# A change to a kernel

A Trainium2 kernel in Tile. Each change is traced through the code before it is run; then its result is given, and at the end why.

## The inputs

From the reference program:

~~~python
D_MODEL = 2048
BATCH = 1
SEQ = 256
DEPTH = 1
HEAD_DIM = 128
N_HEADS_TOTAL = D_MODEL // HEAD_DIM
N_DIFF_HEADS = N_HEADS_TOTAL // 2
N_MOBA_HEADS = N_HEADS_TOTAL - N_DIFF_HEADS
DIFF_SUB = HEAD_DIM // 2
DIFF_W = N_DIFF_HEADS * HEAD_DIM
MOBA_W = N_MOBA_HEADS * HEAD_DIM
MIX_W = DIFF_W + MOBA_W
IN_COLS = 3 * DIFF_W + 3 * MOBA_W
ROPE_THETA = 500000.0
ROT_FRACTION = 4
MOBA_BLOCK = 256
MOBA_TOPK = 3
MOBA_Q_CHUNK = 32
DIFF_Q_CHUNK = 128
FFN_DIM = 5632
CONV_W = 3
LN_EPS = 1e-5
RMS_EPS = 1e-5
DEEPNORM_ALPHA = (2.0 * DEPTH) ** 0.25
DEEPNORM_BETA = (8.0 * DEPTH) ** -0.25
DIFF_SCALE = DIFF_SUB ** -0.5
MOBA_SCALE = HEAD_DIM ** -0.5
kernel_name = "hymba_diffattn_moba_convffn_deepnorm"
_drawn_inputs = setup_inputs
def setup_inputs(seed: int = 0) -> dict:
    key = jax.random.key(seed)
    ks = jax.random.split(key, 16)
    f32 = jnp.float32
    x = jax.random.normal(ks[0], (BATCH, SEQ, D_MODEL), f32)
    w_in = jax.random.normal(ks[1], (DEPTH, D_MODEL, IN_COLS), f32) * D_MODEL ** -0.5
    col_scale = np.ones((IN_COLS,), np.float32)
    col_scale[2 * DIFF_W:3 * DIFF_W] = DEEPNORM_BETA
    col_scale[3 * DIFF_W + 2 * MOBA_W:] = DEEPNORM_BETA
    w_in = w_in * jnp.asarray(col_scale)
    lambda_q1 = jax.random.normal(ks[2], (DEPTH, DIFF_SUB), f32) * 0.1
    lambda_k1 = jax.random.normal(ks[3], (DEPTH, DIFF_SUB), f32) * 0.1
    lambda_q2 = jax.random.normal(ks[4], (DEPTH, DIFF_SUB), f32) * 0.1
    lambda_k2 = jax.random.normal(ks[5], (DEPTH, DIFF_SUB), f32) * 0.1
    subln_g = 1.0 + 0.02 * jax.random.normal(ks[6], (DEPTH, HEAD_DIM), f32)
    w_out = jax.random.normal(ks[7], (DEPTH, MIX_W, D_MODEL), f32) * (MIX_W ** -0.5 * DEEPNORM_BETA)
    ln1_g = 1.0 + 0.02 * jax.random.normal(ks[8], (DEPTH, D_MODEL), f32)
    ln1_b = 0.02 * jax.random.normal(ks[9], (DEPTH, D_MODEL), f32)
    w_up = jax.random.normal(ks[10], (DEPTH, D_MODEL, 2 * FFN_DIM), f32) * (D_MODEL ** -0.5 * DEEPNORM_BETA)
    conv_w = jax.random.normal(ks[11], (DEPTH, CONV_W, FFN_DIM), f32) * CONV_W ** -0.5
    conv_b = 0.02 * jax.random.normal(ks[12], (DEPTH, FFN_DIM), f32)
    w_down = jax.random.normal(ks[13], (DEPTH, FFN_DIM, D_MODEL), f32) * (FFN_DIM ** -0.5 * DEEPNORM_BETA)
    ln2_g = 1.0 + 0.02 * jax.random.normal(ks[14], (DEPTH, D_MODEL), f32)
    ln2_b = 0.02 * jax.random.normal(ks[15], (DEPTH, D_MODEL), f32)
    return {"x": x, "w_in": w_in, "lambda_q1": lambda_q1, "lambda_k1": lambda_k1,
            "lambda_q2": lambda_q2, "lambda_k2": lambda_k2, "subln_g": subln_g,
            "w_out": w_out, "ln1_g": ln1_g, "ln1_b": ln1_b, "w_up": w_up,
            "conv_w": conv_w, "conv_b": conv_b, "w_down": w_down,
            "ln2_g": ln2_g, "ln2_b": ln2_b}
def setup_inputs(seed=0):
    import zlib
    import numpy as np
    out = dict(_drawn_inputs(seed))
    spreads = {}
    factors = {'lambda_k2': 6.342,
     'subln_g': 22.26,
     'ln1_g': 7.716,
     'ln1_b': 7.487,
     'conv_b': 8.0,
     'ln2_g': 7.737,
     'ln2_b': 7.666}
    for name, (base, spread) in spreads.items():
        noise = np.random.default_rng([zlib.crc32(name.encode()), seed]).standard_normal(out[name].shape)
        drawn = base * np.exp(spread * noise) if base else spread * noise
        out[name] = __import__('jax').numpy.asarray(drawn.astype(out[name].dtype))
    for name, factor in factors.items():
        out[name] = (out[name] * factor).astype(out[name].dtype)
    return out
~~~

## The kernel

This version passes the check below. Parts that the changes do not touch are left out, as marked.

~~~python
import math
from contextlib import ExitStack
import numpy as np
import concourse.bass as bass
import concourse.tile as tile
from concourse import mybir
from concourse.masks import make_identity
from concourse._compat import with_exitstack
F32 = mybir.dt.float32
F32R = mybir.dt.float32r
AF = mybir.ActivationFunctionType
ALU = mybir.AluOpType
P = 128
D = 2048
S = 256
HD = 128
NH = 16
NDIFF = 8
# ... lines 19 to 21 left out
FT = FFN // P
ROPE_THETA = 500000.0
LN_EPS = 1e-5
RMS_EPS = 1e-5
ALPHA = 2.0 ** 0.25
DIFF_SCALE = SUB ** -0.5
MOBA_SCALE = HD ** -0.5
LAM_INIT = 0.8 - 0.6 * math.exp(0.0)
MASKED = -3.0e38
C_G1, C_B1, C_W, C_CB, C_SG = 0, KT, 2 * KT, 2 * KT + 3 * FT, 2 * KT + 4 * FT
N_COLS = C_SG + 1
PAIRED = 2
WARM = 10
# ... lines 35 to 42 stand in the diff
def hymba_layer(ctx: ExitStack, tc: tile.TileContext, a: dict):
    nc = tc.nc
    PE, DVE, ACT, POOL, SP = nc.tensor, nc.vector, nc.scalar, nc.gpsimd, nc.sync
    def pool(name, bufs=1, space=None):
        kw = {} if space is None else {"space": space}
        return ctx.enter_context(tc.tile_pool(name=name, bufs=bufs, **kw))
    keep = pool("keep")
    splits = pool("splits", 6)
    work = pool("work", 2)
    psum = pool("psum", 1, bass.MemoryType.PSUM)
# ... lines 53 to 55 left out
    loaded, parts, waiting = {}, {}, {}
    stream = []
    for n in range(2):
        for p in range(VP):
            stream.append(("v", p, n, None))
    for h in range(NH):
        stream.append(("q", h, 0, a["w_qk"][h, 0]))
        stream.append(("k", h, 0, a["w_qk"][h, 1]))
    for half in range(2):
        for j in range(8):
            stream.append(("o", half, j, a["w_o"][half, j]))
    for f in range(FT):
        stream.append(("g", f, 0, a["w_u"][f, 0]))
# ... lines 69 to 75 stand in the diff
    first_o = next(i for i, s in enumerate(stream) if s[0] == "o")
    first_u = next(i for i, s in enumerate(stream) if s[0] == "g")
    first_d = next(i for i, s in enumerate(stream) if s[0] == "d")
    def pieces(i, half=None):
        cuts = [0, 2048] if half is None and stream[i][0] != "v" else [0, 1024, 2048]
        both = [(x, y) for x, y in zip(cuts, cuts[1:])]
        return [p for p in both if half is None or p[0] // 1024 == half]
    def rows_of(p, x, y):
        return 2 * p + x // 512, 2 * p + y // 512
    turn = [0, 1, 2, 3]
    def raw_tile(last=False):
        n = turn.pop(0)
        if not last:
            turn.append(n)
        return keep.tile([P, 2048], F32, name="raw", tag=f"raw{n}"), n
    def load_down(t, p, n):
        b = t.rearrange("p (b c) -> p b c", c=512)
        src = [a["w_d"][2 * p + k][:, n * 1024:(n + 1) * 1024].rearrange("p (b c) -> p b c", c=512) for k in range(2)]
        SP.dma_start(b[:, 0:4:3], src[0])
        SP.dma_start(b[:, 1:3], src[1])
    def load(i):
        if i >= NS or i in loaded or (i, 0) in parts:
# ... lines 98 to 106 left out
        if stream[i][0] == "d":
            load_down(t, *stream[i][1:3])
            return
        for x, y in pieces(i):
            if stream[i][0] == "v":
                _, p, n, _ = stream[i]
# ... lines 113 to 118 left out
    def by_dma(i, half):
        kind, h, _, _ = stream[i]
        return kind == "k" and h < NDIFF and half == 1
    def split(i, half, both=None):
# ... lines 123 to 125 left out
        if both is None:
            o = MOVE_AT if stream[i][0] in "vod" or i - first_u in (0, 1) else 0
            hi, lo = (splits.tile([P, 1088], F32R, name=n)[:, o:o + 1024] for n in ("hi", "lo"))
        else:
            hi, lo = both[:, half], both[:, 2 + half]
# ... lines 131 to 140 left out
        parts[i, half] = (hi, lo)
    def split_hi(i, half):
# ... lines 143 to 145 left out
        hi, lo = (splits.tile([P, 1088], F32R, name=n)[:, o:o + 1024] for n in ("hi", "lo"))
        t = loaded[i] if half == 0 else loaded.pop(i)
        ACT.activation(hi, t[:, half * 1024:half * 1024 + 1024], AF.Copy)
        parts[i, half] = (hi, lo)
        waiting[i, half] = t
    def split_lo(i, half):
        if (i, half) in waiting:
            hi, lo = parts[i, half]
            t = waiting.pop((i, half))
            DVE.tensor_tensor(lo, t[:, half * 1024:half * 1024 + 1024], hi.bitcast(F32), ALU.subtract)
    def split_first(i):
        t = loaded.pop(i)
        for c in range(2):
            parts[i, c] = tuple(splits.tile([P, 1088], F32R, name=n)[:, MOVE_AT:MOVE_AT + 1024] for n in ("hi", "lo"))
        for k in range(2):
            split_x(2 * i + k, 2 * i + k + 1)
            for c in range(2):
                hi, lo = (x[:, k * 512:k * 512 + 512] for x in parts[i, c])
                src = t[:, c * 1024 + k * 512:c * 1024 + k * 512 + 512]
                ACT.activation(hi, src, AF.Copy)
                DVE.tensor_tensor(lo, src, hi.bitcast(F32), ALU.subtract)
    def weights(i, x, w):
        hi, lo = parts[i, x // 1024]
# ... lines 169 to 185 left out
    def load_consts():
# ... lines 187 to 193 left out
        src = a["lams"]
# ... lines 195 to 198 left out
        half = keep.tile([P, 2], F32, name="half")
        POOL.memset(half, -0.5)
        cst["half"] = half
        cst["lam4"] = lam4
    def lambdas():
        vec, lam4 = cst["vec"], cst["lam4"]
        pr = keep.tile([P, 2, SUB], F32, name="pr", tag="sin_m")
        DVE.tensor_tensor(pr[:, 0], lam4[:, 0], lam4[:, 1], ALU.mult)
        DVE.tensor_tensor(pr[:, 1], lam4[:, 2], lam4[:, 3], ALU.mult)
        ls = keep.tile([P, 4], F32, name="ls")
        DVE.reduce_sum(ls[:, 0:2], pr, axis=mybir.AxisListType.X)
        ACT.activation(ls[:, 2:4], ls[:, 0:2], AF.Exp)
        nlam = keep.tile([P, 2], F32, name="nlam")
        DVE.tensor_tensor(nlam[:, 0:1], ls[:, 3:4], ls[:, 2:3], ALU.subtract)
        DVE.tensor_scalar(nlam[:, 1:2], nlam[:, 0:1], -LAM_INIT, None, op0=ALU.add)
        cst["nlam"] = nlam[:, 1:2]
        sg = keep.tile([P, 1], F32, name="sg")
# ... lines 216 to 219 left out
    def mm_feature(dst, i, t2):
        for k in range(KT):
            if k == KT // 2:
                middle(i)
            wh, wl = weights(i, k * P, P)
            mm(dst, wh, t2[:, k].rearrange("p j t -> p (j t)"), k == 0, False)
            mm(dst[:, 0:S], wl, t2[:, k, 0], False, k == KT - 1)
    def added(dst, src):
        ACT.activation(dst, src[:, S:2 * S], AF.Copy)
        DVE.tensor_tensor(dst, src[:, 0:S], dst, ALU.add)
    def mm_token(dst, i, x, ah, al, first, last):
        w = [weights(i, x + c * 512, 512) for c in range(len(dst))]
        for c, d in enumerate(dst):
            mm(d, ah, w[c][0], first, False)
        for c, d in enumerate(dst):
            mm(d, ah, w[c][1], False, False)
        for c, d in enumerate(dst):
            mm(d, al, w[c][0], False, last)
    heads = {}
    def head(j, h):
        if j not in heads:
            heads[j] = keep.tile([P, NH, S], F32R, name=("mh", "ml")[j], tag=("ma", "mb")[j])
        return heads[j][:, h]
    vals = keep.tile([P, 4, 2, 512], F32, name="val", tag="big")
    att = {}
    after = {}
# ... lines 246 to 251 stand in the diff
    def qk_bank(h, j):
        return bank[3 if h == j == 0 else (j + 1) % 2]
    def qk_out(h, j):
        if j == 0:
            att[h] = work.tile([P, 2, S], F32, name="m1")
        added(att[h][:, j], qk_bank(h, j))
    def rope(h):
        qk = att[h]
        if h < NDIFF:
# ... lines 261 to 266 left out
        sh = work.tile([P, 2, S], F32, name="sh", bufs=1)
        DVE.stream_shuffle(sh.rearrange("p j t -> p (j t)"), qk.rearrange("p j t -> p (j t)"), mask)
        DVE.tensor_tensor(qk, qk, c, ALU.mult)
        DVE.tensor_tensor(sh, sh, s, ALU.mult)
        DVE.tensor_tensor(qk, qk, sh, ALU.add)
    def products(h):
# ... lines 273 to 277 left out
        ks = [qk[j * r:(j + 1) * r, 1] for j in range(n)]
        for j in range(n):
            mm(SB[j][:, 0:P], qs[j][:, 0:P], ks[j][:, 0:P], True, True)
        for j in range(n):
            mm(SB[j][:, P:3 * P], qs[j][:, P:2 * P], ks[j], True, True)
    def scores(h):
        n = 2 if h < NDIFF else 1
        scale = DIFF_SCALE if h < NDIFF else MOBA_SCALE
        mx = work.tile([P, 4], F32, name="mx")
# ... lines 287 to 293 stand in the diff
                    e[:, o:o + w], sb[:, o:o + w], cst["mask"][:, 2 * P - w:], scale=1.0, scalar=MASKED,
                    op0=ALU.add, op1=ALU.max, accum_out=mx[:, 2 * j + t:2 * j + t + 1])
            es.append(e)
        DVE.tensor_scalar(nm[:, :2 * n], mx[:, :2 * n], -scale, None, op0=ALU.mult)
        att[h] = es, nm, scale
    def exps(h):
        es, nm, scale = att[h]
        n = len(es)
        sm = work.tile([P, 4], F32, name="sm")
        for j in range(n):
            for t, (o, w) in enumerate(((0, P), (P, 2 * P))):
                i = 2 * j + t
                ACT.activation(es[j][:, o:o + w], es[j][:, o:o + w], AF.Exp, bias=nm[:, i:i + 1], scale=scale,
                               accum_out=sm[:, i:i + 1])
        att[h] = es, sm
    def probs(h):
        es, sm = att[h]
        n = len(es)
        rs = work.tile([P, 4], F32, name="rs")
# ... lines 313 to 316 left out
        for t, (o, w) in enumerate(((0, P), (P, 2 * P))):
            if n == 2:
                DVE.tensor_scalar(es[1][:, o:o + w], es[1][:, o:o + w], rs[:, 2 + t:3 + t], None, op0=ALU.mult)
                DVE.scalar_tensor_tensor(p[:, o:o + w], p[:, o:o + w], rs[:, t:t + 1], es[1][:, o:o + w],
                                         op0=ALU.mult, op1=ALU.add)
# ... lines 322 to 328 left out
    def probs_out(h):
        pt = work.tile([P, 3 * P], F32, name="pt")
        ACT.activation(pt, TB[:, 0:3 * P], AF.Copy)
        att[h] = pt
    def mixed(h, scale):
        scale = cst["sg"] if scale else None
        src = OB[:, S:2 * S]
        hi, lo = head(0, h), head(1, h)
        if scale is None:
            ACT.activation(hi, src, AF.Copy)
            DVE.tensor_tensor(lo, src, hi.bitcast(F32), ALU.subtract)
# ... lines 340 to 342 left out
    def out_diff(h):
        pt, v = att[h], vals[:, h // 4]
# ... lines 345 to 348 left out
    def out_norm(h):
        on = work.tile([P, S], F32, name="on")
# ... lines 351 to 357 left out
        att[h] = on, rr
    def out_scaled(h):
        on, rr = att[h]
        for t in range(2):
            o = slice(t * P, (t + 1) * P)
            ACT.activation(on[:, o], OB[:, o], AF.Copy, scale=rr[:, t:t + 1])
        att[h] = on
    def out_diff_t(h):
        on = att.pop(h)
        for t in range(2):
            PE.transpose(OB[:, S + t * P:S + (t + 1) * P], on[:, t * P:(t + 1) * P], cst["ident"])
    def out_moba(h):
        pt, v = att.pop(h), vals[:, h // 4]
        c = slice((h % 4) * HD, (h % 4 + 1) * HD)
        mm(OB[:, S:2 * S], v[:, 0, c], pt[:, 0:S], True, False)
        mm(OB[:, S + P:2 * S], v[:, 1, c], pt[:, S:S + P], False, True)
    gb = {}
    stats = {}
    def load_gb(which, both):
        for j, n in enumerate(("g", "b")):
            t = both[:, j]
            src = a[f"ln{which}_{n}"]
            SP.dma_start(t, bass.AP(tensor=src.tensor, offset=src.offset, ap=[[0, P], [1, D]]))
            gb[n] = t
    def z_piece(t, c, src, ln, w=512, alpha=ALPHA):
        s = slice(c * w, (c + 1) * w)
        DVE.scalar_tensor_tensor(z[:, t, s], z[:, t, s], alpha, src, op0=ALU.mult, op1=ALU.add)
        if (ln, t) not in stats:
            stats[ln, t] = work.tile([P, D // w, 6], F32, name=f"st{w}")
        DVE.bn_stats(stats[ln, t][:, c], z[:, t, s])
    def ln_stats(t, ln):
        mv = work.tile([P, 2], F32, name="mv")
        ve = work.tile([P, 1], F32, name="ve")
        rstd = work.tile([P, 1], F32, name="rstd")
        DVE.bn_aggr(mv, stats[ln, t].rearrange("p c s -> p (c s)"))
        DVE.tensor_scalar(ve, mv[:, 1:2], LN_EPS, None, op0=ALU.add)
        POOL.tensor_tensor(rstd, ve, cst["half"][:, 0:1], ALU.pow)
        return mv, rstd
    kept = {}
    def act_ring():
        if "ring" not in kept:
            t = kept["ring"] = keep.tile([P, 4096], F32, name="ring", tag="mb")
            kept["raw"], kept["gb"] = t[:, 1536:3584], t[:, 3584:]
            kept["parts"], kept["sums"] = (dram.tile([PT - LATE, P, 4, S], F32R, name=n) for n in ("dparts", "dsums"))
        return kept["ring"][:, 0:1536].rearrange("p (n k t) -> p n k t", k=2, t=S)
    def act_pair(p):
# ... lines 404 to 410 stand in the diff
            return
        _, p, _, j = stream[i]
        if "back" not in kept:
            kept["back"] = keep.tile([P, 4, 4, S], F32R, name="back", tag="big")
        t = down_slot()[:, 14:].rearrange("p a (b t) -> p (a b) t", t=S) if i == NS - 1 else kept["back"][:, j % 4]
        POOL.dma_start(t, kept["parts"][p])
        for h in range(2):
            aparts[i, h] = t[:, 2 * h], t[:, 2 * h + 1]
        if seven(i):
            if "sback" not in kept:
                kept["sback"] = keep.tile([P, 2, 4, S], F32R, name="sback", tag="mb")
            t = kept["sback"][:, j % 2]
            POOL.dma_start(t, kept["sums"][p])
            sums[i] = [(t[:, 2 * h, k * P:(k + 1) * P], t[:, 2 * h + 1, k * P:(k + 1) * P]) for h in range(2)
                       for k in range(2)]
    def down_slot():
        if "slot" not in kept:
            kept["slot"] = keep.tile([P, 16, 512], F32R, name="slot", tag="t2")
        return kept["slot"]
    gates = {}
    def gate_in(f, g):
        vec = cst["vec"]
        gates[f] = work.tile([P, S], F32, name="gc", tag="on")
        ACT.activation(gates[f], g, AF.Identity, bias=vec[:, C_CB + f:C_CB + f + 1],
                       scale=vec[:, C_W + 2 * FT + f:C_W + 2 * FT + f + 1])
    def gate_taps(f, g):
        gc = gates[f]
        w = [cst["vec"][:, C_W + j * FT + f:C_W + j * FT + f + 1] for j in range(2)]
        DVE.scalar_tensor_tensor(gc[:, 1:], g[:, 0:S - 1], w[1], gc[:, 1:], op0=ALU.mult, op1=ALU.add)
        DVE.scalar_tensor_tensor(gc[:, 2:], g[:, 0:S - 2], w[0], gc[:, 2:], op0=ALU.mult, op1=ALU.add)
    def gate_out(f):
        ACT.activation(gates[f], gates[f], AF.Silu)
    def act_out(f, u):
        DVE.tensor_tensor(act_pair(f // 2)[:, f % 2], u, gates.pop(f), ALU.mult)
    aparts, sums = {}, {}
    sevens = [p for kind, p, n, j in stream if (kind, n) == ("d", 1) and j in SEVEN["d"][1]]
    def seven(i):
        kind, p, n, j = stream[i]
# ... lines 449 to 457 stand in the diff
        for j, (kind, q, _, _) in enumerate(stream):
            if kind == "d" and q == p:
                aparts[j, k] = (hi, lo)
    gap = []
    def act_sums(i):
        kind, p, _, _ = stream[i]
        if kind == "d":
            return
        x = [xraw[:, k * S:(k + 1) * S] for k in (2 * p + 1, 2 * p)]
        f = work.tile([P, 2, 2, P], F32, name="vf", tag="sh", bufs=1)
        f = [f[:, 0], f[:, 1]]
        a11, a21, a12, a22 = (x[k][:, t * P:(t + 1) * P] for k in range(2) for t in range(2))
        DVE.tensor_tensor(f[0][:, 0], a21, a11, ALU.subtract)
        DVE.tensor_tensor(f[0][:, 1], a22, a21, ALU.subtract)
        DVE.tensor_tensor(f[1][:, 0], f[0][:, 1], a11, ALU.add)
        DVE.tensor_tensor(f[1][:, 1], a12, f[1][:, 0], ALU.subtract)
        sums[i] = f
    def act_sums_split(i):
        if stream[i][0] == "d":
            return
        f = sums[i]
        out = []
        for j in range(2):
# ... lines 481 to 488 stand in the diff
        sums[i] = out
    blocks = {}
    def blocks_raw(i):
        kind, p, n, _ = stream[i]
        t = loaded[i].rearrange("p (b c) -> p b c", c=512)
        if kind == "d":
            slot = down_slot()
            hi, lo = slot[:, 0:7], slot[:, 7:14]
        else:
            lo = keep.tile([P, 7, 512], F32R, name="vlo", tag="ma")
            hi = keep.tile([P, 7, 512], F32R, name="vhi", tag="mb")
        b11, _, b22, b12 = ORDER[kind]
        f = [work.tile([P, 512], F32, name="tf", tag="m1") for _ in range(2)]
        blocks[i] = (hi, lo, f)
        if kind == "v":
            ACT.activation(lo[:, 0:3], t[:, 0:3], AF.Copy, scale=-1.0)
            POOL.dma_start(lo[:, 0:3], t[:, 0:3], accum_op=ALU.add)
        DVE.tensor_tensor(f[0], t[:, b11], t[:, b12], ALU.subtract)
        DVE.tensor_tensor(f[1], t[:, b12], t[:, b22], ALU.add)
        for j in range(2):
            ACT.activation(hi[:, 3 + j], f[j], AF.Copy)
        if kind == "v":
            ACT.activation(hi[:, 0:3], t[:, 0:3], AF.Copy)
    def blocks_lo(i, *js):
        hi, lo, f = blocks[i]
        for j in js:
            DVE.tensor_tensor(lo[:, 3 + j], f[j % 2 if j < 2 else 0], hi[:, 3 + j].bitcast(F32), ALU.subtract)
    def blocks_whole(i):
        if stream[i][0] == "d":
            hi, lo, _ = blocks[i]
            t = raws_of.pop(i).rearrange("p (b c) -> p b c", c=512)
            ACT.activation(hi[:, 0:3], t[:, 0:3], AF.Copy)
            DVE.tensor_tensor(lo[:, 0:3], t[:, 0:3], hi[:, 0:3].bitcast(F32), ALU.subtract)
    raws_of = {}
    def blocks_sum(i, j):
        t = loaded[i].rearrange("p (b c) -> p b c", c=512)
        f = blocks[i][2]
        _, b21, b22, _ = ORDER[stream[i][0]]
        DVE.tensor_tensor(f[0], t[:, b21 if j else b22], f[0], ALU.subtract)
        if j == 1:
            raws_of[i] = loaded.pop(i)
    def blocks_hi(i, j):
        hi, _, f = blocks[i]
        ACT.activation(hi[:, 5 + j], f[0], AF.Copy)
    CB = ((bank[0], bank[1]), (bank[2], bank[3]))
    MB = {1: bank[4], 5: bank[5], 6: bank[6], 7: bank[7]}
    counts, total = {}, {}
    def mm_count(key, dst, lhs, rhs):
        n = counts[key] = counts.get(key, 0) + 1
        if key in total:
            mm(dst, lhs, rhs, n == 1, n == total[key])
    def mm_three(key, dst, lhs, rhs):
        for x, y in ((0, 0), (0, 1), (1, 0)):
            mm_count(key, dst, lhs[x], rhs[y])
    def mm_d(i, t, cs, k):
        kind, _, n, _ = stream[i]
        ts = slice(t * P, (t + 1) * P)
        ah, al = (x[:, ts] for x in aparts[i, k])
        w = [weights(i, 1024 * c + 512 * k if kind == "v" else (1536 * c if k == 0 else 512 + 512 * c), 512) for c in cs]
        for lhs, j in ((ah, 0), (ah, 1), (al, 0)):
            for c, wc in zip(cs, w):
                mm_count((kind, n, t, c), CB[t][c], lhs, wc[j])
    def mm_pair(i, c, k):
        kind, _, n, _ = stream[i]
        ah, al = aparts[i, k]
        w = weights(i, 1024 * c + 512 * k, 512)
        for lhs, j in ((ah, 0), (al, 0), (ah, 1)):
            for t in range(2):
                mm_count((kind, n, t, c), CB[t][c], lhs[:, t * P:(t + 1) * P], w[j])
    def mm_seven(i, then={}):
        kind, _, n, _ = stream[i]
        hi, lo, _ = blocks.pop(i)
        s3, s1, s2, s4 = sums.pop(i)
        (h0, l0), (h1, l1) = (aparts[i, k] for k in ((0, 1) if kind == "d" else (1, 0)))
        a11, a12, a22 = (h0[:, 0:P], l0[:, 0:P]), (h1[:, 0:P], l1[:, 0:P]), (h1[:, P:], l1[:, P:])
        b11, b21, b22, _ = ORDER[kind]
        for m, lhs, b in ((5, s1, 3), (7, s3, 4), (6, s2, 5), (4, a22, 6), (1, a11, b11), (2, a12, b21), (3, s4, b22)):
            t, c = {2: (0, 0), 3: (0, 1), 4: (1, 0)}.get(m, (None, None))
            key, dst = ((kind, n, m), MB[m]) if t is None else ((kind, n, t, c), CB[t][c])
            if m == 4:
                middle(i)
            mm_three(key, dst, lhs, (hi[:, b], lo[:, b]))
# ... lines 571 to 597 stand in the diff
        DVE.tensor_tensor(side["t"][:, 1, j], f, side["t"][:, 0, j].bitcast(F32), ALU.subtract)
    def s_hi(j):
        ACT.activation(side["sh"][j], side["s"][j], AF.Copy)
    def s_lo(j):
        DVE.tensor_tensor(side["sl"][j], side["s"][j], side["sh"][j].bitcast(F32), ALU.subtract)
    def down_act_sums(p):
        x, f = act_pair(p), side["s"]
# ... lines 605 to 625 stand in the diff
            for t in range(2):
                for c in range(2):
# ... lines 628 to 633 stand in the diff
        load(i)
    for i in range(WARM):
        mm(bank[7], idle[:, 0:P], idle, True, True)
    for i in range(2):
        split_first(i)
        load(4 + i)
    split(2, 0)
    def begin(i):
        urgent(i)
        j = i + 2
# ... lines 644 to 646 left out
        elif j - 1 < NS and seven(j - 1):
# ... lines 648 to 659 left out
    def middle(i):
# ... lines 661 to 669 left out
        elif i + 3 < NS and not seven(i + 3):
            split(i + 3, 0)
        pending(i + 0.5)
    def urgent(i):
        for _, _, fn, args in sorted((x for x in after.get(i, ()) if x[0] < LATER), key=lambda x: x[:2]):
# ... lines 675 to 684 left out
    def v_shared(n):
# ... lines 686 to 688 left out
        for t, c, m in ((0, 1, 5), (1, 1, 5), (0, 0, 0), (None, None, 6), (0, 1, 0), (None, None, 7), (1, 0, 0), (1, 1, 0)):
            dst = u if t is None else v[t, c]
# ... lines 691 to 693 left out
    def run_v(i):
        _, p, n, _ = stream[i]
# ... lines 696 to 725 left out
    def run_a(i):
        kind, h, _, _ = stream[i]
# ... lines 728 to 767 left out
    def mm_o(i, kk, t):
        _, half, j, _ = stream[i]
# ... lines 770 to 773 left out
    def mm_o_columns(i, t, c):
        _, half, j, _ = stream[i]
# ... lines 776 to 820 left out
        hi = hh[:, 4 * c:4 * c + 4, ts]
# ... lines 822 to 824 left out
    def mm_first(t, c):
        ts = slice(t * P, (t + 1) * P)
        for kk in range(4):
            k = 4 * c + kk
            wh, wl = weights(first_u + k // 8, k % 8 * S, S)
            dst = bank[4 + t][:, 0:S]
# ... lines 831 to 891 left out
    split(first_u + 2, 0)
    split(first_u + 2, 1)
    load(first_u + 6)
# ... lines 895 to 897 left out
    for j in range(2):
        split(first_u + 3, j)
        done(first_u + j)
    load(first_u + 7)
    split(first_u + 4, 0)
    def load_piece(r):
        c, j = divmod(r, 2)
        src = a["ln1_g" if j == 0 else "ln1_b"]
        SP.dma_start(kept["gb"], bass.AP(tensor=src.tensor, offset=src.offset + c * 512, ap=[[0, P], [1, 512]]))
    def h_piece(r, t):
        c, j = divmod(r, 2)
        y = z[:, t, c * 512:(c + 1) * 512]
        if j == 0:
            DVE.scalar_tensor_tensor(y, y, ALPHA, kept["gb"], op0=ALU.mult, op1=ALU.mult)
        else:
            DVE.scalar_tensor_tensor(y, kept["gb"], ALPHA, y, op0=ALU.mult, op1=ALU.add)
    halves = {}
    def up_copy(i):
        t = work.tile([P, 2, S], F32, name="ub", tag="sh", bufs=1)
        ACT.activation(t.rearrange("p j t -> p (j t)"), up_bank(i), AF.Copy)
        halves[i] = t
    def up_bank(i):
        j = i - first_u
        return bank[j if j < 8 else 3]
    def up_sum(i):
        u = halves[i]
        DVE.tensor_tensor(u[:, 0], u[:, 0], u[:, 1], ALU.add)
        return u[:, 0]
    def up_products(i):
        dst = up_bank(i)
        for k in range(KT):
            if i == first_u + 2 and k == KT // 2:
                for t in range(2):
                    first_t(t)
# ... lines 932 to 941 stand in the diff
        if i == first_u + 3:
            gate_in(0, bank[0][:, 0:S])
            gate_taps(0, bank[0][:, 0:S])
        if i > first_u + 2:
# ... lines 946 to 963 stand in the diff
            gate_taps(f, u)
# ... lines 965 to 1012 stand in the diff
        if i == first_d - 1:
            split_act(first_d, 1)
            split_act(first_d + 1, 0)
        if i == first_u + 2:
            act_ring()
# ... lines 1018 to 1064 stand in the diff
        for j in range(512 // w):
            DVE.bn_stats(stats[2, t][:, c * 512 // w + j], z[:, t, c * 512 + j * w:c * 512 + (j + 1) * w])
    last = range(NS - PAIRED_END, NS)
    eps = work.tile([P, 1], F32, name="eps", tag="ss")
    root = work.tile([P, 1], F32, name="root", tag="ss")
    DVE.memset(eps, LN_EPS)
    ACT.activation(root, eps, AF.Sqrt)
    def mm_d_end(j):
        for i in last:
            for k in range(2):
                wh, wl = weights(i, 1536 - 512 * k + j * 256, 256)
                ah, al = (x[:, P:2 * P] for x in aparts[i, k])
                dst = MB[5 + j][:, 0:256]
                mm(dst, ah, wh, i == last[0] and k == 0, False)
                mm(dst, ah, wl, False, False)
                mm(dst, al, wh, False, i == last[-1] and k == 1)
    for part in range(2):
        at(first_d + LATE + part, shared_out, 0, part)
    for i in range(first_d, NS - PAIRED_END):
        begin(i)
        _, p, n, j = stream[i]
        if i == last[0] - 1:
            act_back(last[3])
            ends = (down_slot()[:, 0:8].rearrange("p (a b) c -> p a (b c)", b=2),
                    keep.tile([P, 4, 1024], F32R, name="end", tag="mb"))
            for j, end in zip(last[2:], ends):
                for k in range(2):
                    split(j, k, end)
            for part in range(2):
                shared_out(1, part)
        if seven(i):
            mm_seven(i)
        else:
            for k in range(2):
                mm_d(i, 0, [0, 1], k)
            if n == 0 and p == PT - 1:
                for c in range(2):
                    z_add(0, 0, c, CB[0][c])
            elif i < last[0] - 1:
                middle(i)
            for k in range(2):
                mm_d(i, 1, [0, 1], k)
            done(i)
            if n == 0 and p == PT - 1:
                for c in range(2):
                    z_add(0, 1, c, CB[1][c])
                middle(i)
                for t in range(2):
                    for c in range(2):
                        at(i + 6 + 3 * t, z_stats, t, c, (512, 256)[t])
        for k in range(2):
            aparts.pop((i, k))
    out = a["out"].rearrange("(t p) d -> t p d", p=P)
    def centre(mv, rstd):
        nm = work.tile([P, 1], F32, name="nm2")
        DVE.scalar_tensor_tensor(nm, mv[:, 0:1], -1.0, rstd, op0=ALU.mult, op1=ALU.mult)
        return nm
    def finish_pool(t, nm, rstd, c):
        s = slice(c * 512, (c + 1) * 512)
        ACT.activation(z[:, t, s], z[:, t, s], AF.Identity, scale=rstd, bias=nm)
        POOL.tensor_tensor(z[:, t, s], z[:, t, s], gb["g"][:, s], ALU.mult)
        POOL.tensor_tensor(z[:, t, s], z[:, t, s], gb["b"][:, s], ALU.add)
    def centred(t, mv, c):
        s = slice(c * 512, (c + 1) * 512)
        DVE.scalar_tensor_tensor(z[:, t, s], z[:, t, s], mv[:, 0:1], gb["g"][:, s], op0=ALU.subtract, op1=ALU.mult)
    def scaled(t, rstd, o, w):
        s = slice(o, o + w)
        DVE.scalar_tensor_tensor(z[:, t, s], z[:, t, s], rstd, gb["b"][:, s], op0=ALU.mult, op1=ALU.add)
    def store(t, c0, c1):
        SP.dma_start(out[t][:, c0:c1], z[:, t, c0:c1])
    gv = work.tile([P, P], F32, name="gv", tag="on")[0:32]
    vhl = work.tile([P, 2, P], F32R, name="vhl", tag="pt")
    vh, vl = vhl[0:32, 0], vhl[0:32, 1]
    side = work.tile([P, P], F32R, name="side", tag="m1")[0:6]
    raw_rows = keep.tile([P, D // 2], F32, name="rr", tag="raw0")
    rows = keep.tile([P, D // 2], F32R, name="rows", tag="raw1")
    for j, n in enumerate(("g", "b")):
        SP.dma_start(gv[16 * j:16 * j + 16], a[f"ln2_{n}"].rearrange("(k c) -> k c", c=P))
    for c in range(2):
# ... lines 1144 to 1146 left out
        z_piece(0, 2 + c, CB[0][c], 2, alpha=1.0)
        if c == 0:
            ACT.activation(vh, gv, AF.Copy)
            DVE.tensor_tensor(vl, gv, vh.bitcast(F32), ALU.subtract)
            for j, part in enumerate((vh, vh, vl)):
                for r in range(2):
                    SP.dma_start(raw_rows[2 * j + r:2 * j + r + 1].rearrange("o (k c) -> o k c", c=P),
                                 part[16 * r:16 * r + 8].bitcast(F32))
    z_add(1, 1, 1, CB[1][1])
    g_at = (bank[3], bank[7])
    for c in range(2):
        ACT.activation(g_at[c], gb["g"][:, c * 512:(c + 1) * 512], AF.Copy)
# ... lines 1159 to 1181 left out
    ends = (bank[0], bank[1])
# ... lines 1183 to 1267 left out
~~~

## The check

Each version is built for the chip and then run in the instruction-level simulator with its race detector on. The run must end, and the outputs must be finite and agree with the reference within bounds. A version can fail by a data race, a semaphore race, a deadlock, NaN or inf, wrong values, a read of memory that it has not written, or a refusal by the build. The simulator fills memory that was never written with NaN and refuses most reads of bytes that still belong to an earlier tile. Tile gives a tile its slot at its first write; tiles of one tag take their slots in the order in which the code first writes them, while other ready work may be reordered; a deadlock over slots is found when the kernel is built.

## Change 1, to the kernel above

~~~diff
--- before.py
+++ after.py
@@ -35,8 +35,9 @@
 PAIRED_END = 4
 PT = FT // 2
 VP = KT // 2
-SEVEN = {"v": ((), range(1, 8, 3)), "d": (range(PT - 2), range(3, 16, 3))}
 LATE = 2
+EARLY = 10
+SEVEN = {"v": ((), range(1, 8, 3)), "d": (range(PT - LATE), (3, 6))}
 ORDER = {"v": (1, 0, 2, 3), "d": (0, 1, 2, 3)}
 MOVE_AT, STAND_AT = 8, 8
 @with_exitstack
@@ -69,7 +70,7 @@
         stream.append(("u", f, 0, a["w_u"][f, 1]))
     for p in range(PT - 2, PT):
         stream.append(("d", p, 0, p))
-    for j, p in enumerate((*range(PT - LATE, PT), PT - LATE - 1, *range(PT - LATE - 1))):
+    for j, p in enumerate((*range(PT - LATE, PT), PT - LATE - 1, *range(EARLY, PT - LATE - 1))):
         stream.append(("d", p, 1, j))
     NS = len(stream)
     first_q = 2 * VP
@@ -246,6 +247,13 @@
     LATER = 9
     def at(step, fn, *args, rank=LATER):
         after.setdefault(step, []).append((rank, len(after.get(step, ())), fn, args))
+    e_tile, e_count = {}, [0, 0]
+    def e_place(j, dtype=F32):
+        if dtype not in e_tile:
+            e_tile[dtype] = keep.tile([P, 6, 3 * P], dtype, name="e", tag="e")
+        n = e_count[j] % 3
+        e_count[j] += 1
+        return e_tile[dtype][:, 3 * j + n]
     def score_banks(h):
         return (bank[2], bank[3]) if h < NDIFF and h % 2 else (bank[4], bank[5])
     TB, OB = bank[6], bank[7]
@@ -287,7 +295,7 @@
         nm = work.tile([P, 4], F32, name="nm")
         es = []
         for j in range(n):
-            e = work.tile([P, 3 * P], F32, name=f"e{j}", bufs=3)
+            e = e_place(j)
             sb = score_banks(h)[j]
             for t, (o, w) in enumerate(((0, P), (P, 2 * P))):
                 DVE.tensor_tensor_reduce(
@@ -404,7 +412,7 @@
         return act_ring()[:, p % 3]
     def act_spill(p):
         SP.dma_start(kept["parts"][p].bitcast(F32), side["x"].bitcast(F32))
-        if p in sevens:
+        if p < EARLY or p in sevens:
             SP.dma_start(kept["sums"][p].bitcast(F32), side["sp"].bitcast(F32))
     def act_back(i):
         if i >= NS or stream[i][2] == 0 or stream[i][1] >= PT - LATE:
@@ -449,9 +457,11 @@
         return kind in SEVEN and (j if kind == "d" else p) in SEVEN[kind][n] and (kind, n) != ("d", 0)
     def split_act(i, k):
         _, p, n, _ = stream[i]
-        hi, lo = (work.tile([P, S], F32R, name=n, tag="pt") if (p, k) == (PT - 1, 1) else
-                  work.tile([P, STAND_AT + S], F32R, name=n, tag=g, bufs=3)[:, STAND_AT:]
-                  for n, g in (("ah", "e0"), ("al", "e1")))
+        if "ends" not in kept:
+            kept["ends"] = keep.tile([P, 6, 3 * P], F32R, name="ends", tag="e")
+        n = 2 * (p - PT + LATE) + k
+        hi, lo = (work.tile([P, S], F32R, name=g, tag="pt") if (p, k) == (PT - 1, 1) else
+                  kept["ends"][:, 3 * j + n, STAND_AT:STAND_AT + S] for j, g in enumerate(("ah", "al")))
         src = act_pair(p)[:, k]
         ACT.activation(hi, src, AF.Copy)
         DVE.tensor_tensor(lo, src, hi.bitcast(F32), ALU.subtract)
@@ -481,8 +491,11 @@
             o = (STAND_AT, 0)[j]
             if j == 1 and not gap:
                 gap.append(work.tile([P, 8], F32, name="gap", bufs=1))
-            hi, lo = (work.tile([P, o + S], F32R, name=n, tag=g, bufs=b)[:, o:].rearrange("p (k t) -> p k t", t=P)
-                      for n, g, b in ((("vh", "e0", 3), ("vl", "e1", 3)), (("wh", "pt", 2), ("wl", "on", 2)))[j])
+            if j == 0:
+                hi, lo = (e_place(k, F32R)[:, o:o + S] for k in range(2))
+            else:
+                hi, lo = (work.tile([P, S], F32R, name=n, tag=g) for n, g in (("wh", "pt"), ("wl", "on")))
+            hi, lo = (x.rearrange("p (k t) -> p k t", t=P) for x in (hi, lo))
             ACT.activation(hi, f[j], AF.Copy)
             DVE.tensor_tensor(lo, f[j], hi.bitcast(F32), ALU.subtract)
             out += [(hi[:, k], lo[:, k]) for k in range(2)]
@@ -571,27 +584,58 @@
             if m in then:
                 then[m]()
     side, raw0 = {}, {}
-    def down_raw(p):
-        if p >= PT - 2:
+    jobs = []
+    for p in range(EARLY):
+        jobs.append((1, p, 4 * p + 8, 2 if p == EARLY - 1 else 4))
+    jobs.append((0, 0, 4 * EARLY + 6, 4))
+    for p in range(EARLY, PT - LATE):
+        jobs.append((0, p, 4 * p + 10, 2))
+        if p - EARLY + 1 < EARLY:
+            jobs.append((0, p - EARLY + 1, 4 * p + 12, 2))
+    FLUSH = EARLY
+    def fresh(j):
+        return jobs[j][1] >= EARLY or jobs[j][0] == 1
+    def steps(u):
+        for j, (_, _, first, length) in enumerate(jobs):
+            if first <= u < first + length:
+                k = 4 // length
+                return j, range((u - first) * k, (u - first + 1) * k)
+        return -1, range(u - 4, u - 3) if 4 <= u < 8 else range(0)
+    def down_raw(j):
+        if j >= len(jobs):
             return
-        if p % 2 == 0:
-            if p == 0:
+        n, p, _, _ = jobs[j]
+        if j % 2 == 0:
+            if j == 0:
                 side["raw"] = raw_tile(True)
             else:
                 side["raw"] = keep.tile([P, 2048], F32, name="raw", tag=f"raw{side['raw'][1]}"), side["raw"][1]
-            raw0[p] = side["raw"][0]
-        else:
-            raw0[p] = kept["raw"]
-        load_down(raw0[p], p, 0)
-    def raw_of(p):
-        return raw0[p].rearrange("p (b c) -> p b c", c=512)
+            raw0[j] = side["raw"][0]
+        else:
+            raw0[j] = kept["raw"]
+        load_down(raw0[j], p, n)
+    def raw_of(j):
+        return raw0[j].rearrange("p (b c) -> p b c", c=512)
+    def operands(j):
+        if fresh(j):
+            return side["x"], side["sp"]
+        if "more" not in side:
+            t = keep.tile([P, 2304], F32R, name="more", tag="e")
+            side["more"] = [t[:, o:o + 1024].rearrange("p (a t) -> p a t", t=S) for o in (0, 1024)]
+        return side["more"]
+    def act_reload(j):
+        if j >= len(jobs) or fresh(j):
+            return
+        for t, src in zip(operands(j), (kept["parts"], kept["sums"])):
+            POOL.dma_start(t, src[jobs[j][1]])
     def down_tiles():
         side["t"] = keep.tile([P, 2, 4, 512], F32R, name="tslot", tag="ma")
         side["f"] = [work.tile([P, 512], F32, name="tf", tag="m1") for _ in range(2)]
         side["s"] = [keep.tile([P, 2, P], F32, name="sf", tag=g) for g in ("cos_m", "sin_m")]
         side["sp"] = keep.tile([P, 4, S], F32R, name="sp", tag="four")
-        side["sh"], side["sl"] = ([side["sp"][:, 2 * j + i].rearrange("p (k t) -> p k t", t=P) for j in range(2)]
-                                  for i in range(2))
+        side["sh"], side["sl"] = shares(side["sp"])
+    def shares(sp):
+        return ([sp[:, 2 * j + i].rearrange("p (k t) -> p k t", t=P) for j in range(2)] for i in range(2))
     def t_hi(j, f):
         ACT.activation(side["t"][:, 0, j], f, AF.Copy)
     def t_lo(j, f):
@@ -605,21 +649,23 @@
         DVE.tensor_tensor(f[0], x[:, :, P:2 * P], x[:, 0].rearrange("p (t c) -> p t c", c=P), ALU.subtract)
         DVE.tensor_tensor(f[1][:, 0], f[0][:, 1], x[:, 0, 0:P], ALU.add)
         DVE.tensor_tensor(f[1][:, 1], x[:, 1, 0:P], f[1][:, 0], ALU.subtract)
-    def down_products(p):
-        t, r, x = side["t"], side["r"], side["x"]
-        sh, sl = side["sh"], side["sl"]
+    def down_products(j):
+        t, r = side["t"], side["r"]
+        x, sp = operands(j)
+        sh, sl = shares(sp)
+        n = "early" if jobs[j][0] else 0
         (s3, s1), (s2, s4) = ([(sh[j][:, k], sl[j][:, k]) for k in range(2)] for j in range(2))
         a11, a12, a22 = ((x[:, k], x[:, k + 1]) for k in (0, 2, 2))
         a11, a12, a22 = ([y[:, c:c + P] for y in b] for b, c in ((a11, 0), (a12, 0), (a22, P)))
         for m, lhs, w, b in ((5, s1, t, 0), (7, s3, t, 1), (6, s2, t, 2), (4, a22, t, 3), (1, a11, r, 0), (2, a12, r, 1),
                              (3, s4, r, 2)):
             at_ = {2: (0, 0), 3: (0, 1), 4: (1, 0)}.get(m)
-            key, dst = (("d", 0, m), MB[m]) if at_ is None else (("d", 0, *at_), CB[at_[0]][at_[1]])
-            for x, y in ((0, 0), (0, 1), (1, 0)):
-                yield key, dst, lhs[x], w[:, y, b]
+            key, dst = (("d", n, m), MB[m]) if at_ is None else (("d", n, *at_), CB[at_[0]][at_[1]])
+            for y, z_ in ((0, 0), (0, 1), (1, 0)):
+                yield key, dst, lhs[y], w[:, z_, b]
     for kind, pairs in (("v", VP), ("d", PT)):
         for n in range(2):
-            np_ = pairs - (PAIRED_END if kind == "d" and n == 1 else 0)
+            np_ = pairs - (PAIRED_END + EARLY if kind == "d" and n == 1 else 0)
             n7 = len(SEVEN[kind][n])
             for m in MB:
                 total[kind, n, m] = 3 * n7
@@ -628,6 +674,8 @@
                     total[kind, n, t, c] = 6 * (np_ - n7) + (3 * n7 if (t, c) != (1, 1) else 0)
                     if kind == "d" and n == 1 and (t, c) != (1, 1):
                         total[kind, n, t, c] += 6 * PAIRED_END
+    for m in (*MB, (0, 0), (0, 1), (1, 0)):
+        total[("d", "early", m) if m in MB else ("d", "early", *m)] = 3 * EARLY
     idle = keep.tile([P, 512], mybir.dt.bfloat16, name="idle", tag="cos_m")
     DVE.memset(idle, 0.0)
     for i in range(4):
@@ -932,10 +980,40 @@
             wh, wl = weights(i, k * P, P)
             mm(dst, wh, h2[:, k].rearrange("p j t -> p (j t)"), k == 0, False)
             mm(dst[:, 0:S], wl, h2[:, k, 0], False, k == KT - 1)
-    CUTS = (0, 5, 10, 15, 21)
+    def cuts(j, u):
+        _, _, first, length = jobs[j]
+        if length == 2:
+            c = (0, 9, 21)
+        elif j == FLUSH:
+            c = (0, 0, 7, 14, 21)
+        else:
+            c = (0, 5, 10, 15, 21)
+        return c[u - first], c[u - first + 1]
+    def z_add(n, t, c, src):
+        s = slice((2 * n + c) * 512, (2 * n + c + 1) * 512)
+        DVE.tensor_tensor(z[:, t, s], z[:, t, s], src, ALU.add)
+    def shared_out(n, part, early=False):
+        if part == 0:
+            kept["u"] = kept["gb"] if early else work.tile([P, 512], F32, name="u", tag="sh", bufs=1)
+        u = kept["u"]
+        if part == 0:
+            ACT.activation(u, MB[1], AF.Copy)
+            z_add(n, 0, 1, MB[5])
+            z_add(n, 1, 1, MB[5])
+            z_add(n, 0, 0, u)
+            DVE.tensor_tensor(u, MB[6], u, ALU.add)
+        else:
+            z_add(n, 0, 1, u)
+            DVE.tensor_tensor(u, MB[7], u, ALU.add)
+            z_add(n, 1, 0, u)
+            z_add(n, 1, 1, u)
     def up_step(i):
         q, s = divmod(i - first_u, 4)
-        p, now, nxt = q - 2, 2 <= q, 1 <= q < PT - 1
+        j, now = steps(i - first_u)
+        nxt = now if j + 1 < len(jobs) else ()
+        new = now if j >= 0 and fresh(j) else ()
+        if j < 0:
+            now = new = ()
         f = (i - 1 - first_u) // 2
         up_products(i)
         u = None
@@ -946,18 +1024,27 @@
             u = up_sum(i - 1)
             if s % 2 == 0:
                 act_out(f, u)
+        if j == FLUSH and 0 in now:
+            shared_out(1, 0, True)
+        if j == FLUSH and 1 in now:
+            shared_out(1, 1, True)
+        if j == FLUSH and 2 in now:
+            for t, c in ((1, 0), (0, 0), (0, 1)):
+                z_add(1, t, c, CB[t][c])
         split_hi(i + 2, 0)
         if s % 2 == 1 and u is not None:
             gate_in(f, u)
-        if s == 0 and now:
+        if 0 in now:
             if "r" not in side:
                 t = keep.tile([P, 4096], F32R, name="rslot", tag="big")
                 side["r"] = t[:, 0:3072].rearrange("p (a b c) -> p a b c", b=3, c=512)
                 side["x"] = t[:, 3072:].rearrange("p (a t) -> p a t", t=S)
-            w = raw_of(p)
-            ACT.activation(side["r"][:, 1], w[:, 0:3], AF.Copy, scale=-1.0)
-            POOL.dma_start(side["r"][:, 1], w[:, 0:3], accum_op=ALU.add)
+            w = raw_of(j)
+            if fresh(j):
+                ACT.activation(side["r"][:, 1], w[:, 0:3], AF.Copy, scale=-1.0)
+                POOL.dma_start(side["r"][:, 1], w[:, 0:3], accum_op=ALU.add)
             DVE.tensor_tensor(side["f"][0], w[:, 1], side["f"][0], ALU.subtract)
+        if 0 in new:
             s_hi(1)
         split_lo(i + 2, 0)
         if s % 2 == 1 and u is not None:
@@ -965,48 +1052,51 @@
         if i == first_u + 3:
             gate_out(0)
             act_out(0, bank[0][:, S:2 * S])
-        if s == 0 and now:
+        if 0 in now:
             t_hi(3, side["f"][0])
+        if 0 in new:
             s_lo(1)
         split_hi(i + 2, 1)
         if s % 2 == 1 and u is not None:
             gate_out(f)
-        if s == 0 and now:
+        if 0 in now:
             t_lo(3, side["f"][0])
-            r = q - 2
-            if r < 8:
-                h_piece(r, 0)
-        if s == 1 and now:
-            x, y = act_pair(p), side["x"]
+        if s == 0 and 2 <= q < 10:
+            h_piece(q - 2, 0)
+        if 1 in new:
+            x, y = act_pair(jobs[j][1]), side["x"]
             for h in (1, 0):
                 ACT.activation(y[:, 2 * h], x[:, h], AF.Copy)
                 DVE.tensor_tensor(y[:, 2 * h + 1], x[:, h], y[:, 2 * h].bitcast(F32), ALU.subtract)
-            ACT.activation(side["r"][:, 0, 0], raw_of(p)[:, 0], AF.Copy)
+        if 1 in now:
+            r_hi(j, 0, 1)
         split_lo(i + 2, 1)
-        if s == 1 and nxt:
-            if q == 1:
+        if 1 in nxt:
+            if j < 0:
                 down_tiles()
-            w = raw_of(p + 1)
+            w = raw_of(j + 1)
             DVE.tensor_tensor(side["f"][0], w[:, 0], w[:, 3], ALU.subtract)
-            down_act_sums(p + 1)
-        if s == 2:
-            if now:
-                ACT.activation(side["r"][:, 0, 1:3], raw_of(p)[:, 1:3], AF.Copy)
-            if nxt:
-                w = raw_of(p + 1)
-                t_hi(0, side["f"][0])
-                DVE.tensor_tensor(side["f"][1], w[:, 3], w[:, 2], ALU.add)
-                t_lo(0, side["f"][0])
-                t_hi(1, side["f"][1])
-                t_lo(1, side["f"][1])
-            if now and q - 2 < 8:
-                h_piece(q - 2, 1)
-        if s == 3 and nxt:
-            w = raw_of(p + 1)
+            if fresh(j + 1):
+                down_act_sums(jobs[j + 1][1])
+        if 2 in now:
+            r_hi(j, 1, 3)
+        if 2 in nxt:
+            w = raw_of(j + 1)
+            t_hi(0, side["f"][0])
+            DVE.tensor_tensor(side["f"][1], w[:, 3], w[:, 2], ALU.add)
+            t_lo(0, side["f"][0])
+            t_hi(1, side["f"][1])
+            t_lo(1, side["f"][1])
+        if s == 2 and 2 <= q < 10:
+            h_piece(q - 2, 1)
+        if 3 in nxt:
+            w = raw_of(j + 1)
             DVE.tensor_tensor(side["f"][0], w[:, 2], side["f"][0], ALU.subtract)
-            s_hi(0)
+            if fresh(j + 1):
+                s_hi(0)
             t_hi(2, side["f"][0])
-            s_lo(0)
+            if fresh(j + 1):
+                s_lo(0)
             t_lo(2, side["f"][0])
         if i == first_d - 2:
             split_act(first_d, 0)
@@ -1018,47 +1108,37 @@
             down_raw(0)
         if q == 1 and s == 0:
             down_raw(1)
-        if s == 3 and q >= 2:
-            down_raw(q)
-        if s == 1 and now:
-            act_spill(p)
+        if 3 in now:
+            down_raw(j + 2)
+        if 1 in new:
+            act_spill(jobs[j][1])
+        if 0 in now:
+            act_reload(j + 1)
         if s == 2 and 1 <= q < 9:
             load_piece(q - 1)
-        if s == 2 and p == (PT - 3) // 2 * 2:
+        if 2 in now and j == (len(jobs) - 1) // 2 * 2:
             turn.insert(0, side["raw"][1])
             load(i + 5)
         load(i + (5 if len(turn) == 3 else 6))
         if i == first_d - 1:
             load_gb(2, keep.tile([P, 2, D], F32, name="gb2", tag="ma"))
         if now:
-            if s == 0:
-                side["products"] = list(down_products(p))
-            for key, dst, lhs, rhs in side["products"][CUTS[s]:CUTS[s + 1]]:
+            if 0 in now:
+                side["products"] = list(down_products(j))
+            x, y = cuts(j, i - first_u)
+            for key, dst, lhs, rhs in side["products"][x:y]:
                 mm_count(key, dst, lhs, rhs)
         up_copy(i)
         done(i)
+    def r_hi(j, x, y):
+        w, r = raw_of(j)[:, x:y], side["r"]
+        ACT.activation(r[:, 0, x:y], w, AF.Copy)
+        if not fresh(j):
+            DVE.tensor_tensor(r[:, 1, x:y], w, r[:, 0, x:y].bitcast(F32), ALU.subtract)
     for i in range(first_u + 2, first_d):
         up_step(i)
     act_out(FT - 1, up_sum(first_d - 1))
     split_act(first_d + 1, 1)
-    def z_add(n, t, c, src):
-        s = slice((2 * n + c) * 512, (2 * n + c + 1) * 512)
-        DVE.tensor_tensor(z[:, t, s], z[:, t, s], src, ALU.add)
-    def shared_out(n, part):
-        if part == 0:
-            kept["u"] = work.tile([P, 512], F32, name="u", tag="sh", bufs=1)
-        u = kept["u"]
-        if part == 0:
-            ACT.activation(u, MB[1], AF.Copy)
-            z_add(n, 0, 1, MB[5])
-            z_add(n, 1, 1, MB[5])
-            z_add(n, 0, 0, u)
-            DVE.tensor_tensor(u, MB[6], u, ALU.add)
-        else:
-            z_add(n, 0, 1, u)
-            DVE.tensor_tensor(u, MB[7], u, ALU.add)
-            z_add(n, 1, 0, u)
-            z_add(n, 1, 1, u)
     def z_stats(t, c, w):
         if (2, t) not in stats:
             stats[2, t] = work.tile([P, D // w, 6], F32, name=f"st{w}")
~~~

### Trace

1. The diff in order.
   - Constants: `EARLY = 10`. `SEVEN["d"]` becomes `(range(PT - LATE), (3, 6))`.
   - Stream: the "d", n=1 entries drop p = 0..9.
   - `e_place`: one keep tile per dtype, tag "e", `[P, 6, 3 * P]`. It replaces the work tags e0 and e1 in `scores`, `act_sums_split` and `split_act`.
   - `act_spill`: sums are also spilled for p < 10.
   - `jobs`, `steps`, `fresh`, `operands`, `act_reload`: down work during the up phase becomes a job list, with "more" on tag "e".
   - `down_products`, `total`: key "early" on banks 0-2 and 4-7.
   - `up_step`: work is gated by job steps, job 10 starts with a flush into z, and `z_add` and `shared_out` move earlier.

2. Stream counts. FT = 44 gives PT = 22. The "d" entries are p = 20, 21 with n=0, then 20, 21, 19, 10..18 with n=1. That is 2 + 12 = 14, so NS = first_d + 14. With `PAIRED_END = 4`, `last` is first_d+10..first_d+13. The loop `for i in range(first_d, NS - PAIRED_END)` therefore runs first_d..first_d+9, where it used to reach first_d+19.

3. Job times, with u = i - first_u. Early jobs p = 0..8 start at 8, 12, .., 40 with length 4, and p = 9 takes 44-45. Job 10, (0,0), takes 46-49. After it p = 10 takes 50-51, (0,1) takes 52-53, and so on to (0,9) at 84-85 and p = 19 at 86-87. first_d is u = 88, so all 30 jobs fit without overlap.

4. Are the activations ready, and not yet overwritten in the three-slot ring? `act_out(2p+1)` falls at u = 4p+4, and slot reuse begins at u = 4p+14. An early job reads the pair at 4p+5 and 4p+9 (p = 9: 41 and 44). For p ≥ 10 the reads come no later than 4p+10; p = 10 reads at 47 and 50, and p = 19 at 84 and 86. Every read falls inside its window.

5. Do next-job preparations overwrite operands still needed? Products 0-2 use t0, 3-5 t1, 6-8 t2, 9-11 t3, and 12-20 use r. With length 2, `(0, 9, 21)` issues 0..8 in the first trip, and t0-t2 and s_hi(0) are rewritten in the second. Job 10 with `(0, 0, 7, 14, 21)` issues 0..6 at u=47, rewrites t0 and t1 at 48, issues 7, 8 there, and rewrites t2 at 49. Each rewrite follows the last reader in code order, so Tile's tracked write-after-read edges cover it.

6. Who fills r's low half for a reloaded job? `r_hi` does: `DVE.tensor_tensor(r[:, 1, x:y], w, r[:, 0, x:y].bitcast(F32), ALU.subtract)`, column 0 at step 1 and columns 1-2 at step 2. Product 12 is issued no earlier than step 2. All operands are in SBUF, legal for VectorE.

7. Reload. `act_reload(10)` runs at u=44 from `parts[0]` and `sums[0]`, spilled at u=9. Sums are whole by step 1, since `s_lo(1)` is at step 0. `act_reload(12)` runs at u=50, after job 10's last read at 49. Reloaded jobs never follow one another, and "more" uses 2048 of its 2304 columns.

8. Can tag "e" deadlock? Its tiles are first written as F32R (v phase), F32 (`scores`), more (u=44), ends (u=86). `act_sums_split` returns for "d", so the F32R tile ends with the v entries. "more" is last read at 85. `split_act` uses rows n = 0, 1, 2 plus 3j. The slot is 6 × 384 × 4 = 9216 bytes, equal to the two old tags of three 1536-byte buffers. No cycle appears.

9. Flush. Totals per early key are 3 * 10 = 30, met by the ten early jobs. Part 0 at u=46 reads banks for M1, M5, M6, and part 1 at 47 reads M7 before products 0..6 restart M5, M7, M6. The three CB banks are read at 48, before product 9 restarts CB[1][0]. The scratch `kept["gb"]` was last read by `h_piece` at u=38, and z is fully scaled by then. By the Trainium skill's PSUM page, `first_mm` clears the written bits of a whole bank; each key here has its own bank. The n=0 totals also agree: 20 jobs give 60, and two paired entries 12, against 6*2 + 3*20 = 72.

10. The n=1 totals: np_ = 22 - 14 = 8, n7 = 2, and entries j = 0..7 with j = 3, 6 as sevens agree. `sback` uses j % 2 = 1 then 0. The seven at first_d+8 ends before "end" and the slot rows are written at first_d+9.

11. With the shorter loop, which deferred calls still get a step? `at(first_d + LATE + part, shared_out, 0, part)` gives first_d+2 and +3, both inside. The statistics are queued when `n == 0 and p == PT - 1`, which is i = first_d+1:
   `at(i + 6 + 3 * t, z_stats, t, c, (512, 256)[t])`.
   For t = 0 this is first_d+7, inside. For t = 1 it is first_d+10, and the loop's last trip is first_d+9. Previously first_d+10 was well inside.

12. Does another line run that step? `urgent(i)` takes `after.get(i, ())`, and only ranks below LATER; these calls have rank LATER. `middle(i)` ends with `pending(i + 0.5)`. At first_d+9 the guard `elif i < last[0] - 1` skips `middle`, and even 9.5 is below 10. The bodies of `pending` and `done` and the rest of `begin` are left out, as is much of the ending; a drain there could rescue the calls. No printed line after the loop calls `begin` or `pending`.

13. Consequence. `z_stats(1, 0, 256)` and `z_stats(1, 1, 256)` write four of the eight column groups of `stats[2, 1]`, shape `[P, 8, 6]`. `ln_stats` aggregates the whole tile: `DVE.bn_aggr(mv, stats[ln, t].rearrange("p c s -> p (c s)"))`. For t = 1 half the statistics would be read without ever being written. For t = 0 the first half comes from first_d+7 and the rest from `z_piece`, so that half of the output is sound.

14. Weighing. Job scheduling, flush, spills and tag "e" close on printed lines. The lost step is independent of schedule: the last visited step is first_d+9 and the queued one is first_d+10. The forecast is a read of unwritten statistics in the second layer norm, appearing as NaN if the read itself is not refused. The doubt lies in the unprinted bodies of `pending` and `done`.

Verdict before the run: it reads memory that it has not written, or goes out of bounds (chance of passing: 30 in 100).

### Result

The version read memory that it had not written, or went out of bounds.

~~~text
RuntimeError: Attempt to read data for sbuf tensor st256_9856 (id: 1180) accessed memory that's partially uninitialized
~~~

## Trying a fix

Steps 11 to 13 found it: `st256_9856` is `stats[2, 1]`, whose first four groups depend on `z_stats` calls queued for first_d+10, after the last trip, first_d+9. The repair must queue them earlier, yet after `shared_out(0, 1)` at first_d+3; mending the queueing line keeps the shorter loop.

~~~diff
--- before.py
+++ after.py
@@ -1192,5 +1192,5 @@
                 for t in range(2):
                     for c in range(2):
-                        at(i + 6 + 3 * t, z_stats, t, c, (512, 256)[t])
+                        at(i + 4 + 2 * t, z_stats, t, c, (512, 256)[t])
         for k in range(2):
             aparts.pop((i, k))
~~~

With i = first_d+1 the calls move to first_d+5 and first_d+7. Both steps are visited by the loop, and both follow `shared_out` at first_d+3, so the n=0 columns should be final and all eight groups written. No tile, bank or matmul count changes. The remaining risk lies in the left-out body of `pending`, and in wrong values from the reloaded jobs or the early flush, which the first fault may have hidden. Chance of passing: 77 in 100.

The patched version passed the check.

The run confirms that both `z_stats` calls for t = 1 are now executed; the patched version was not run on a chip. The patch cures the fault and keeps the whole change. It also moves the t = 0 calls from first_d+7 to first_d+5, which the fault did not need. "The repair must queue them earlier" is too strong: draining them right after the loop would also do.

## Why change 1 failed

A call queued by step number runs only if its step is visited or something drains the leftovers. The rule follows from the printed `at`, `urgent` and `pending(i + 0.5)`; the body of `pending` is left out, and the message and the passing patch bear the rule out. Before the change the loop reached first_d+19, which protected the t = 1 statistics. A chip would be harmed too (not run): by the code the mean and variance for t = 1 would come in part from leftover bytes.

The trace in hindsight. The forecast was right, and steps 11 and 12 decided it. Step 12 rested on the left-out bodies of `pending` and `done` and the omitted ending, and step 13 on left-out lines that write the other four groups for t = 1. The result settles that doubt: nothing left out drained the two calls before the statistics were read. It also answers step 14's choice between refusal and NaN: the read was refused. The closures of steps 3 to 10 are consistent with the patched version passing with those lines unchanged. Step 1 is wrong in one detail that does not matter here: `split_act` does not call `e_place`; it takes its rows from `kept["ends"]`, another tile of tag "e".

To carry over. When a change shortens a loop that also drives calls queued by step number, recompute each queued step against the new last trip, for every value of its inner indices, and look for anything that runs what is left over.
